# A change to a kernel

A Trainium2 kernel in raw Bass. Each change is traced through the code before it is run; then its result is given, and at the end why.

## The inputs

From the reference program:

~~~python
D_MODEL = 2048
BATCH = 1
SEQ = 512
DEPTH = 1
MEM_LEN = 256
HEAD_DIM = 128
N_CONV_GROUPS = 4
CONV_W = N_CONV_GROUPS * HEAD_DIM
CONV_K = 31
N_FOX_HEADS = 8
FOX_W = N_FOX_HEADS * HEAD_DIM
N_MEM_HEADS = 4
MEM_W = N_MEM_HEADS * HEAD_DIM
MIX_W = CONV_W + FOX_W + MEM_W
Q_BLOCK = 128
EPS = 1e-6
FORGET_BIAS_INIT = 2.0
SPLITS = (
    CONV_W,
    2 * CONV_W,
    3 * CONV_W,
    3 * CONV_W + FOX_W,
    3 * CONV_W + 2 * FOX_W,
    3 * CONV_W + 3 * FOX_W,
    3 * CONV_W + 3 * FOX_W + N_FOX_HEADS,
    3 * CONV_W + 4 * FOX_W + N_FOX_HEADS,
    3 * CONV_W + 4 * FOX_W + N_FOX_HEADS + MEM_W,
)
D_IN = 3 * CONV_W + 4 * FOX_W + N_FOX_HEADS + 2 * MEM_W
CHUNK = 64
MIX_WIDTH = D_MODEL
ATT_WIDTH = MIX_WIDTH // 2
HG_WIDTH = MIX_WIDTH - ATT_WIDTH
ATT_HEAD_DIM = 128
ATT_HEADS = ATT_WIDTH // ATT_HEAD_DIM
ATT_LEFT_CHUNKS = 8
ATT_BAND = ATT_LEFT_CHUNKS + 1
MAX_REL = 128
HG_EXPAND = 128
HG_HEADS = HG_WIDTH // HG_EXPAND
HG_KDIM = HG_EXPAND
def setup_inputs(seed=0):
    out = dict(first_inputs(seed))
    for name, value in second_inputs(seed + 1).items():
        if name != "x":
            out[name + "_2"] = value
    return out
def setup_inputs(seed=0):
    import zlib
    import numpy as np
    out = dict(_drawn_inputs(seed))
    spreads = {}
    factors = {'norm_g': 2.717,
     'mem_norm_g': 8.0,
     'b_f': 52.144,
     'conv_b': 7.751,
     'conv_ln_g': 5.496,
     'conv_ln_b': 8.0,
     'b_ada_2': 5.746,
     'q_norm_g_2': 8.0,
     'k_norm_g_2': 8.0,
     'rel_bias_2': 2.972,
     'lower_bounds_2': 2.842}
    for name, (base, spread) in spreads.items():
        noise = np.random.default_rng([zlib.crc32(name.encode()), seed]).standard_normal(out[name].shape)
        drawn = base * np.exp(spread * noise) if base else spread * noise
        out[name] = __import__('jax').numpy.asarray(drawn.astype(out[name].dtype))
    for name, factor in factors.items():
        out[name] = (out[name] * factor).astype(out[name].dtype)
    return out
~~~

## The kernel

This version passes the check below. Parts that the changes do not touch are left out, as marked.

~~~python
from contextlib import ExitStack
import concourse.bass as bass
from concourse import mybir
ALU = mybir.AluOpType
ACT = mybir.ActivationFunctionType
AX_X = mybir.AxisListType.X
F32 = mybir.dt.float32
F32R = mybir.dt.float32r
BF16 = mybir.dt.bfloat16
U16 = mybir.dt.uint16
P = 128
D = 2048
KT = D // P
S = 512
# ... lines 15 to 27 left out
NATT = 8
# ... lines 29 to 57 left out
TILE0 = {}
_t = 0
for _name, (_n, _w) in PHASES.items():
    TILE0[_name] = _t
# ... lines 62 to 75 left out
        self.sem, self.base, self.per = sem, {}, {}
# ... lines 77 to 84 left out
        self.eng, self.sem, self.n = eng, sem, 0
    def step(self, ins):
        self.n += 1
        ins.then_inc(self.sem, 1)
    def settle(self):
        if self.n:
            self.eng.wait_ge(self.sem, self.n)
# ... lines 92 to 97 left out
def build(nc, wt, ada, bias, xT, memT, pw, cols_d, consts_d, starts_d, masks_d, spill, c_row, cum_rows, out):
    ctx = ExitStack()
    with ctx:
        def sb(name, shape, dt=F32, stack=ctx):
            return stack.enter_context(nc.sbuf_tensor(name, shape, dt))
        def sem(name):
            return ctx.enter_context(nc.semaphore(name))
        act_hi = sb("act_hi", [P, KT, S], F32R)
        act_lo = sb("act_lo", [P, KT, S], F32R)
# ... lines 107 to 109 left out
        Y = sb("Y", [P, KT, S])
        raw = sb("raw", [P, 2, D])
        w_hi = sb("w_hi", [P, 2, D], F32R)
        w_lo = sb("w_lo", [P, 2, D], F32R)
# ... lines 114 to 117 left out
        mod = sb("mod", [P, 48])
# ... lines 119 to 121 left out
        gall = sb("gall", [P, KT])
# ... lines 123 to 126 left out
        ssq_a = sb("ssq_a", [P, S])
        ssq_b = sb("ssq_b", [P, S])
        r1 = sb("r1", [P, S])
        wk = sb("wk", [P, 4, S])
        ones_r = sb("ones_r", [P, P], F32R)
        ones, ident = consts[:, 0:P], consts[:, P:2 * P]
# ... lines 133 to 139 stand in the diff
        with ExitStack() as early:
            mem_raw = sb("mem_raw", [P, KT, MEM], F32, early)
# ... lines 142 to 149 left out
        c_all = sb("c_all", [P, D], F32, first)
        cT = ssq_a
# ... lines 152 to 179 left out
        ps_s = ctx.enter_context(nc.psum_tensor("ps_s", [P, 2, S], F32))
# ... lines 181 to 193 left out
        s_raw = [sem("s_raw0"), sem("s_raw1")]
# ... lines 195 to 199 left out
        w_hi_done = sem("w_hi_done")
        w_split = sem("w_split")
        proj_done = sem("proj_done")
        evac = [sem("evac0"), sem("evac1")]
        mem_split = sem("mem_split")
        moving = sem("moving")
        moving_hi = sem("moving_hi")
# ... lines 207 to 250 left out
        squares_ready = Count(sem("squares_ready"), out1=4)
        squares_added = Count(sem("squares_added"), out1=2)
        residual_tile = Count(sem("residual_tile"), out1=2)
# ... lines 254 to 268 left out
        scores_masked = Count(sem("scores_masked"), hg=1)
        kv_full = Count(sem("kv_full"), hg=2)
# ... lines 271 to 280 stand in the diff
                probsT_ready, value_ready, heads_full, heads_done, gate_in, gate_soft, gate_log, gate_sig,
                side_full, side_free, side_in, ln_ready, ln_soft, ln_log, ln_sig, pw_in, pw_full,
# ... lines 283 to 294 left out
        def tile_no(phase, i, j):
            return PHASES[phase][1] * i + (TILE0[phase] + j)
        def half(phase, i, j):
            return PHASES[phase][1] // 2 * i + (TILE0[phase] + j) // 2
        def slot(phase, j):
            return (TILE0[phase] + j) % 2
        def loop(eng, phase, body, peel=0, head=0, order=None):
            n = PHASES[phase][0]
            def once(i):
                if order is not None:
                    order.again()
                body(i)
                if order is not None:
                    order.settle()
            if order is not None:
                order.settle()
            for i in range(head):
                once(i)
            if n - peel - head > 1:
                with eng.Fori(head, n - peel) as i:
                    once(i)
            else:
                peel = n - head
            for i in range(n - peel, n):
                once(i)
        block = ctx.enter_context(nc.Block())
        @block.sync
        def _(sp):
            sp.dma_start(cols[:, :], cols_d).then_inc(s_cols, 16)
            for k in range(4):
                c = slice(k * S, (k + 1) * S)
                sp.dma_start(raw[:, 0, c], wt[0][:, c]).then_inc(s_first[k], 16)
                sp.dma_start(Y[:, k, :], xT[:, k, :]).then_inc(s_early[k], 16)
            sp.dma_start(raw[:, 1, :], wt[1]).then_inc(s_raw[1], 16)
            sp.dma_start(Y[:, 4:8, :], xT[:, 4:8, :]).then_inc(s_x[1], 16)
            sp.wait_ge(s_credits, 1)
            def load(phase, i, j, ahead=3):
# ... lines 332 to 334 left out
                sp.wait_ge(w_split, t + ahead)
                s = (TILE0[phase] + j + ahead) % 2
                sp.dma_start(raw[:, s, :], wt[t + ahead]).then_inc(s_raw[s], 16)
            load("quad", 0, 0, 2)
            for g in (2, 3):
                sp.dma_start(Y[:, 4 * g:4 * g + 4, :], xT[:, 4 * g:4 * g + 4, :]).then_inc(s_x[g], 16)
# ... lines 341 to 353 left out
            def ada_piece(g, slot):
# ... lines 355 to 358 left out
                sp.dma_start(ada_ring[:, slot, :], ada[g]).then_inc(s_ada[slot], 16)
# ... lines 360 to 376 left out
            def out1(i):
                for j in range(2):
                    load("out1", i, j)
                    ada_ahead("out1", i, j)
                    sp.wait_ge(residual_tile.sem, residual_tile.at("out1", i, j + 1))
                    sp.dma_start(spill[2 * i + j], Y[:, 2 * i + j, :]).then_inc(s_store[j], 16)
# ... lines 383 to 385 left out
            def att(i):
                sp.wait_ge(bias_used.sem, bias_used.at("att", i, 0))
                sp.dma_start(bt[:, :], bias[i]).then_inc(s_bias, 16)
# ... lines 389 to 393 left out
            loop(sp, "hg", lambda i: [load("hg", i, j) for j in range(4)])
# ... lines 395 to 399 left out
            def out2(i):
                for j in range(2):
# ... lines 402 to 404 left out
                    if not (isinstance(i, int) and i == 7):
                        sp.dma_start(stage2[:, j, :], spill[2 * i + (2 + j)]).then_inc(s_stage[j], 16)
            loop(sp, "out2", out2, peel=2)
            for j in range(2):
                sp.wait_ge(s_store[j], 16 * 16)
# ... lines 410 to 426 stand in the diff
                    mm(o, wh, lo[:, k, 0:n], start=False, stop=False)
                    last = mm(o, wl, hi[:, k, 0:n], start=False, stop=at == KT - 1)
                    if at == KT - 1:
                        last.then_inc(proj_done, 1)
                    elif used is not None:
                        last.then_inc(used, 1)
                    if hooks and at in hooks:
                        hooks[at]()
# ... lines 435 to 456 left out
            def quad():
                banks = (ps_s[:, 0, :], ps_s[:, 1, :], ps_t[:, 0, :], ps_t[:, 1, :])
                for k in range(KT):
# ... lines 460 to 462 left out
                    elif n == 0:
                        pe.wait_ge(w_split, TILE0["quad"] + g + 2)
                    pe.wait_ge(moving, 1 + k + 1)
                    if k == KT - 1:
                        side("xnorm", 0, 0, x_sum)
                    for m in range(4):
# ... lines 469 to 473 left out
                        if n == 3 and m == 3:
                            last.then_inc(proj_done, 1)
# ... lines 476 to 490 left out
            def scores(phase, i, t, q, k):
                pe.wait_ge(qk_ready.sem, qk_ready.at(phase, i, 1))
                pe.wait_ge(scores_free.sem, scores_free.at(phase, i, max(t - 1, 0)))
                w = P * (t + 1)
                mm(ps_s[:, t % 2, 0:w], q[:, t * P:(t + 1) * P], k[:, 0:w], start=True, stop=True,
                   skip_group_check=True).then_inc(scores_full.sem, 1)
# ... lines 497 to 562 left out
            def channel_sum(k):
                def body():
                    pe.wait_ge(side_in.sem, side_in.at("gate", 0, k + 1))
                    for c in range(NCONV):
                        last = mm(ps_x[:, :], ones, (Y[:, c, :], qkv[:, c, :])[k], start=c == 0, stop=c == NCONV - 1)
                    return last
                return lambda: side("gate", 0, k, body)
            project("gate", 0, 0, hooks={3: channel_sum(0)})
            project("gate", 0, 1, hooks={3: channel_sum(1)})
            project("gate", 0, 2)
            project("gate", 0, 3, used=x_used)
# ... lines 574 to 579 left out
                        last = mm(bank, pwt[:, c, m * P:(m + 1) * P], qkv[:, c, :], start=c == 0, stop=c == NCONV - 1)
                    last.then_inc(pw_full.sem, 1)
            late = [*range(4, KT), *range(4)]
# ... lines 583 to 590 stand in the diff
                mm(ps_x[:, :], ones, ssq_a[:, :], start=True, stop=False)
                pe.wait_ge(squares_ready.sem, squares_ready.at("out1", 7, 3))
                mm(ps_o[:, :], ones, wk[:, 3, :], start=False, stop=True).then_inc(norm2_sum, 1)
# ... lines 594 to 602 stand in the diff
                steps += [(j, k) for j in range(2) for k in range(LEAD, KT)]
# ... lines 604 to 610 stand in the diff
                    last = mm(ps_p[:, s, :], wl, act_hi[:, k, :], start=False, stop=k == KT - 1)
                    if k == KT - 1:
                        last.then_inc(proj_done, 1)
            def att(i):
                q, k, v = qkv2[:, 0, :], qkv2[:, 1, :], qkv2[:, 2, :]
                def square_sum(j):
# ... lines 617 to 623 stand in the diff
                    sums, scored = {4: lambda: square_sum(1)}, (10, 11, 14)
# ... lines 625 to 631 stand in the diff
                                            13: lambda: turn_probs("att", i, 1, tp2[:, 0, :]),
                                            14: lambda: turn_probs("att", i, 2, tp2[:, 0, :]),
                                            15: lambda: turn_probs("att", i, 3, tp2[:, 0, :])})
                weigh("att", i, 3, qkv2[:, 3, :], tp2[:, 1, :])
            loop(pe, "att", att, head=1)
            def hg(i):
                def level(n):
                    def body():
# ... lines 640 to 646 left out
                        for t in range(QT):
                            c = slice(t * P, (t + 1) * P)
                            moving, o = (right[:, c], ps_s[:, 0, c]) if n == 0 else (
# ... lines 650 to 686 left out
                project("hg", i, 3, hooks={0: level(3), 2: level(4), 4: level(5), 6: level(6), 8: level(7),
                                           9: lambda: turn_value("hg", i, 1, hvT[:, :], QT),
                                           11: chunk_states, 13: within, 15: across},
                        used=h_used if isinstance(i, int) and i == 7 else None)
# ... lines 691 to 699 left out
        def _(act):
# ... lines 701 to 703 left out
            def split(phase, i, j, ahead=1):
                t = tile_no(phase, i, j) + ahead
                if isinstance(t, int) and t >= NTILES:
                    return
                s = (TILE0[phase] + j + ahead) % 2
                act.wait_ge(s_raw[s], 16 * (half(phase, i, j + ahead) + 1))
                act.wait_ge(proj_done, t if not isinstance(t, int) else max(t, 1))
                fn(w_hi[:, s, :], raw[:, s, :], ACT.Copy).then_inc(w_hi_done, 1)
# ... lines 712 to 724 left out
            def sigmoid(phase, i, j, k, src, dst):
                if src is None:
                    act.wait_ge(proj_done, tile_no(phase, i, j) + 2)
# ... lines 728 to 735 left out
            def x_hi(g):
                for k in range(4 * g, 4 * g + 4):
                    if g == 0:
                        act.wait_ge(s_first[k], 16)
                        c = slice(k * S, (k + 1) * S)
                        fn(w_hi[:, 0, c], raw[:, 0, c], ACT.Copy).then_inc(first_hi, 1)
# ... lines 742 to 744 left out
                    fn(act_hi[:, k, :], Y[:, k, :], ACT.Identity, scale=col("norm_g", k)).then_inc(moving_hi, 1)
            def x_squares(g):
                for k in range(4 * g, 4 * g + 4):
                    if k >= 2:
                        act.wait_ge(sq_y if k % 2 else sq_x, k // 2)
                    fn(wk[:, k % 2, :], Y[:, k, :], ACT.Square).then_inc(sqs, 1)
            def mem_highs(g):
                act.wait_ge(s_mem[g], 16)
                for k in range(4 * g, 4 * g + 4):
                    fn(mem_hi[:, k, :], mem_raw[:, k, :], ACT.Identity, scale=col("mem_norm_g", k)).then_inc(mem_high, 1)
# ... lines 755 to 768 left out
            rows(r1[:, :], ps_x[:, :], D, wk[:, 3, :]).then_inc(side_free.sem, 1)
# ... lines 770 to 789 left out
            rows(mem_norm, ps_x[:, 0:MEM], D, mem_total).then_inc(side_free.sem, 1)
# ... lines 791 to 799 left out
            def mem(i):
# ... lines 801 to 804 left out
                fn(mkv[:, 1, i, :], ps_x[:, 0:MEM], ACT.Copy).then_inc(side_free.sem, 1)
            loop(act, "mem", mem, head=1)
            act.wait_ge(proj_done, tile_no("mem", 3, 1) + 2)
            act.wait_ge(s_cum_rows, 16)
            act.dma_start(Y[:, 4:4 + NFOX, :], cum_rows.unsqueeze(0).broadcast_to([P, NFOX, S])).then_inc(s_cum_all, 16)
            act.wait_ge(s_c_row, 16)
            act.dma_start(c_all[:, :], c_row.rearrange("p k -> (p k)").unsqueeze(0).broadcast_to([P, D])).then_inc(
# ... lines 812 to 815 left out
            def memh(i):
# ... lines 817 to 819 left out
                fn(qkv[:, 3, 0:MEM], mkv[:, 1, i, :], ACT.Copy).then_inc(value_ready.sem, 1)
                act.wait_ge(max_ready.sem, max_ready.at("memh", i, 1))
                for t in range(QT):
                    e = fn(tp[:, 0, t * MEM:(t + 1) * MEM], ps_s[:, t // 2, t % 2 * MEM:(t % 2 + 1) * MEM], ACT.Exp,
                           bias=stat[:, 1, t:t + 1], accum_out=stat[:, 2, t:t + 1])
# ... lines 825 to 828 left out
                fn(stat[:, 4, 0:1], one_c, ACT.Copy).then_inc(exp_done.sem, 1)
                for j in range(MT):
                    act.wait_ge(probsT_full.sem, probsT_full.at("memh", i, j + 1))
                    fn(tp[:, 1, j * S:(j + 1) * S], ps_t[:, j, :], ACT.Copy).then_inc(probsT_ready.sem, 1)
# ... lines 833 to 839 left out
            fn(cn[:, :, :].rearrange("p t h -> p (t h)"), ps_x[:, 0:QT * NFOX], ACT.Copy).then_inc(side_free.sem, 1)
            def exps(phase, i, t, pr):
                act.wait_ge(max_ready.sem, max_ready.at(phase, i, t + 1))
                e = pr[:, CAUSAL[t]:CAUSAL[t] + P * (t + 1)]
                fn(e, e, ACT.Exp, bias=stat[:, 1, t:t + 1], accum_out=stat[:, 2, t:t + 1]).then_inc(exp_done.sem, 1)
            def probsT(phase, i, j, pt):
# ... lines 846 to 848 left out
                fn(pt[:, CAUSAL_T[j]:CAUSAL_T[j] + n], ps_t[:, j % 2, 0:n], ACT.Identity, scale=scale).then_inc(
                    probsT_ready.sem, 1)
            def value_out(phase, i, j, dst):
                act.wait_ge(proj_done, tile_no(phase, i, j) + 2)
                o.step(fn(dst, ps_p[:, slot(phase, j), :], ACT.Copy))
                o.settle()
                act.sem_inc(evac[slot(phase, j)], 1)
                act.sem_inc(value_ready.sem, 1)
            def value_turned(phase, i, k, dst):
                act.wait_ge(side_full.sem, side_full.at(phase, i, k))
                fn(dst, ps_x[:, :], ACT.Copy).then_inc(side_free.sem, 1)
# ... lines 860 to 888 left out
            def ln_silu(channels):
                for c in (*channels, channels[-1] + 1):
                    if c <= channels[-1]:
                        softplus(qkv[:, c, :], Y[:, c, :]).then_inc(ln_soft.sem, 1)
# ... lines 893 to 902 left out
            def y_hi(order_):
                for k in order_:
                    fn(act_hi[:, k, :], Y[:, k, :], ACT.Copy).then_inc(moving_hi, 1)
            act.wait_ge(heads_done.sem, heads_done.at("fox", 7, 1))
            for k in range(4, KT):
                act.wait_ge(x_used, k + 1) if k < KT - 1 else act.wait_ge(proj_done, tile_no("out1", 0, 0) + 1)
                y_hi([k])
            conv_gate(3)
            split("out1", 0, 0)
# ... lines 912 to 914 left out
            def squares(i, j):
                act.wait_ge(residual_tile.sem, residual_tile.at("out1", i, j + 1))
                act.wait_ge(squares_added.sem, squares_added.at("out1", i, j))
                y, s = Y[:, 2 * i + j, :], j % 2
# ... lines 919 to 921 left out
            def out1(i):
                if not (isinstance(i, int) and i == 0):
                    split("out1", i, 0)
# ... lines 925 to 936 stand in the diff
            o.step(fn(wk[:, 2, :], ps_o[:, :], ACT.Ln, scale=1.0 / D, bias=col("eps_square")))
            o.settle()
            fn(wk[:, 2, :], wk[:, 2, :], ACT.Exp, scale=-0.5).then_inc(norm2_rows.sem, 1)
            for k in range(KT):
                if k == 2:
                    act.wait_ge(side_full.sem, side_full.at("norm2", 0, 1))
                    o.step(fn(r1[:, :], ps_x[:, :], ACT.Ln, scale=1.0 / D, bias=eps_c))
                    o.settle()
# ... lines 945 to 957 stand in the diff
                    if j == 0:
                        act.wait_ge(heads_done.sem, heads_done.at("att", i, 0))
                    src = ps_p[:, slot("att", j), :]
                    if isinstance(i, int) and j == 0:
                        src = qkv2[:, 0, :]
                        o.step(fn(src, ps_p[:, slot("att", j), :], ACT.Copy))
                        o.settle()
                        act.sem_inc(evac[slot("att", j)], 1)
                    o.step(fn(wk[:, 0, :], src, ACT.Square))
                    o.settle()
                    fn(sq2_hi[:, :], wk[:, 0, :], ACT.Copy).then_inc(squares_hi.sem, 1)
                def norm_rows(j):
                    act.wait_ge(side_full.sem, side_full.at("att", i, j + 1))
                    o.step(fn(wk[:, 1, :], ps_x[:, :], ACT.Ln, scale=1.0 / P, bias=eps_c))
                    o.settle()
# ... lines 973 to 979 stand in the diff
                    norm(0)
                    split("att", i, 1)
# ... lines 982 to 986 left out
                    exps("att", i, t, tp2[:, 0, :])
                value_out("att", i, 2, qkv2[:, 2, :])
                split("att", i, 3)
                exps("att", i, 3, tp2[:, 0, :])
# ... lines 991 to 995 left out
            def hg(i):
                split("hg", i, 0)
                act.wait_ge(proj_done, tile_no("hg", i, 0) + 2)
                softplus(wk[:, 1, :], ps_p[:, slot("hg", 0), :]).then_inc(gate_soft.sem, 1)
# ... lines 1000 to 1006 left out
                fn(hd[:, 0, :], wk[:, 0, :], ACT.Ln, scale=hcol[:, 1, bass.ds(i, 1)],
                   bias=hcol[:, 2, bass.ds(i, 1)]).then_inc(forget_log.sem, 1)
# ... lines 1009 to 1022 left out
                fn(hkn[:, :, :].rearrange("p t d -> p (t d)"), ps_x[:, :], ACT.Copy).then_inc(side_free.sem, 1)
# ... lines 1024 to 1029 left out
                if isinstance(i, int):
                    for k in range(KT - 1):
                        act.wait_ge(h_used, k + 1)
                        fn(act_hi[:, k, :], Y[:, k, :], ACT.Copy).then_inc(moving_hi, 1)
# ... lines 1034 to 1036 left out
                fn(sq3_hi[:, :], wk[:, 0, :], ACT.Copy).then_inc(squares_hi.sem, 1)
                if isinstance(i, int):
                    act.wait_ge(proj_done, tile_no("hg", i, 3) + 2)
                    softplus(wk[:, 2, :], ps_p[:, slot("hg", 3), :]).then_inc(gate_soft.sem, 1)
# ... lines 1041 to 1046 left out
                fn(ssq_a[:, :], ssq_a[:, :], ACT.Exp, scale=-0.5).then_inc(rms_rows.sem, 1)
# ... lines 1048 to 1051 left out
            act.wait_ge(proj_done, tile_no("out2", 0, 0) + 1)
            act.wait_ge(heads_done.sem, heads_done.at("hg", 7, 1))
            fn(act_hi[:, KT - 1, :], Y[:, KT - 1, :], ACT.Copy).then_inc(moving_hi, 1)
            def out2(i):
                if not (isinstance(i, int) and i == 0):
                    split("out2", i, 0)
                split("out2", i, 1)
            loop(act, "out2", out2, peel=1, head=1)
        @block.vector
        def _(dve):
            o = Order(dve, own["dve"])
            tt, ts, stt = dve.tensor_tensor, dve.tensor_scalar, dve.scalar_tensor_tensor
# ... lines 1064 to 1066 left out
            def split(phase, i, j, ahead=1):
                t = tile_no(phase, i, j) + ahead
                if isinstance(t, int) and t >= NTILES:
                    return
# ... lines 1071 to 1084 stand in the diff
                dve.wait_ge(gate_sig.sem, gate_sig.at(phase, i, k))
            dve.wait_ge(s_credits, 1)
            dve.wait_ge(s_cols, 16)
            def x_lo(g):
                for k in range(4 * g, 4 * g + 4):
                    if g == 0:
                        dve.wait_ge(first_hi, k + 1)
                        c = slice(k * S, (k + 1) * S)
                        last = tt(w_lo[:, 0, c], raw[:, 0, c], w_hi[:, 0, c].bitcast(F32), ALU.subtract)
                        last.then_inc(first_split, 1)
                    dve.wait_ge(moving_hi, 1 + k + 1)
                    stt(act_lo[:, k, :], Y[:, k, :], col("norm_g", k), act_hi[:, k, :].bitcast(F32), ALU.mult,
                        ALU.subtract).then_inc(moving, 1)
                if g == 0:
                    dve.wait_ge(first_split, 4)
                    dve.sem_inc(w_split, 1)
                    dve.sem_inc(w_hi_done, 1)
# ... lines 1102 to 1114 left out
            def log_sigmoid_z(phase, i, k, z, dst):
                dve.wait_ge(gate_soft.sem, gate_soft.at(phase, i, k))
                stt(dst, z, 0.0, dst, ALU.min, ALU.subtract).then_inc(gate_log.sem, 1)
                dve.wait_ge(gate_sig.sem, gate_sig.at(phase, i, k))
            def mem_lows(g):
                for k in range(4 * g, 4 * g + 4):
                    dve.wait_ge(mem_high, k + 1)
                    dve.wait_ge(mem_sq, k + 1)
                    stt(mem_lo[:, k, :], mem_raw[:, k, :], col("mem_norm_g", k), mem_hi[:, k, :].bitcast(F32), ALU.mult,
                        ALU.subtract).then_inc(mem_split, 1)
# ... lines 1125 to 1142 left out
            tt(hcol[:, 4, :], l1, hcol[:, 0, :], ALU.subtract).then_inc(conv_in, 1)
            banks = (ps_s[:, 0, :], ps_s[:, 1, :], ps_t[:, 0, :], ps_t[:, 1, :])
            dve.wait_ge(side_free.sem, side_free.at("xnorm", 0, 1))
            for n in range(2):
                dve.wait_ge(quad_done, 2 * n + 1)
                gate_z("quad", 0, n + 1, banks[2 * n], wk[:, 1, :])
                dve.wait_ge(proj_done, 5) if n else dve.wait_ge(quad_done, 2)
# ... lines 1150 to 1155 left out
            def conv(i):
# ... lines 1157 to 1159 left out
                dve.wait_ge(proj_done, tile_no("conv", i, 0) + 2)
# ... lines 1161 to 1167 left out
                dve.wait_ge(proj_done, tile_no("conv", i, 1) + 2)
# ... lines 1169 to 1172 left out
            dve.wait_ge(evac[slot("conv", 1)], half("conv", 1, 1) + 2)
# ... lines 1174 to 1185 left out
            dve.wait_ge(proj_done, tile_no("flog", 0, 0) + 2)
# ... lines 1187 to 1197 left out
            dve.tensor_tensor_scan(cT[0:NFOX, :], wk[0:NFOX, 3, :], wk[0:NFOX, 2, :], 0.0, ALU.mult,
                                   ALU.add).then_inc(side_in.sem, 1)
            def mem_value(i):
                s0 = slot("mem", 0)
                dve.wait_ge(proj_done, tile_no("mem", i, 0) + 2)
# ... lines 1203 to 1212 left out
            stt(c_act[:, :], col("c_2", 0, KT), 0.0, c_act[:, :], ALU.min, ALU.subtract).then_inc(gate_log.sem, 1)
# ... lines 1214 to 1293 left out
            def ada_step(phase, i, j):
                per, g0 = ADA_PER[phase], ADA_G0[phase]
                for n in range(sum(ADA_AT[phase][:j]), sum(ADA_AT[phase][:j + 1])):
                    w = ada_ring[:, n % 2, :]
                    dve.wait_ge(s_ada[n % 2], 8 * per * i + 16 * ((g0 + n) // 2 + 1))
                    dve.tensor_tensor_reduce(
                        out=w, in0=w, in1=c_all[:, n % 2 * ADA_PIECE:(n % 2 + 1) * ADA_PIECE], scale=1.0, scalar=0.0,
                        op0=ALU.mult, op1=ALU.add, accum_out=halves[:, n:n + 1]).then_inc(ada_used, 1)
# ... lines 1302 to 1311 left out
            def fox(i):
# ... lines 1313 to 1315 left out
                dve.wait_ge(proj_done, tile_no("fox", i, 0) + 2)
                do(stt(qkv[:, 0, :], ps_p[:, slot("fox", 0), :], SCALE, r1[:, :], ALU.mult, ALU.mult))
                dve.sem_inc(evac[slot("fox", 0)], 1)
# ... lines 1319 to 1322 left out
                dve.wait_ge(proj_done, tile_no("fox", i, 1) + 2)
                do(tt(qkv[:, 1, :], ps_p[:, slot("fox", 1), :], r1[:, :], ALU.mult))
                dve.sem_inc(evac[slot("fox", 1)], 1)
# ... lines 1326 to 1339 left out
                tt(Y[:, 4 + i, :], ps_o[:, :], wk[:, 3, :], ALU.mult).then_inc(heads_done.sem, 1)
# ... lines 1341 to 1344 left out
            def conv_gate(j):
                dve.wait_ge(proj_done, tile_no("gate", 0, j) + 2)
                gate_z("gate", 0, j + 1, ps_p[:, slot("gate", j), :], wk[:, 1, :])
                dve.sem_inc(evac[slot("gate", j)], 1)
# ... lines 1349 to 1369 left out
            def ln_silu(channels):
                for c in (*channels, channels[-1] + 1):
                    if c <= channels[-1]:
                        dve.wait_ge(ln_soft.sem, ln_soft.at("gate", 0, c + 1))
                        stt(qkv[:, c, :], Y[:, c, :], 0.0, qkv[:, c, :], ALU.min, ALU.subtract).then_inc(ln_log.sem, 1)
# ... lines 1375 to 1386 left out
            def y_lo(order_):
                for k in order_:
                    lows[0] += 1
                    dve.wait_ge(moving_hi, 1 + KT + lows[0])
                    tt(act_lo[:, k, :], Y[:, k, :], act_hi[:, k, :].bitcast(F32), ALU.subtract).then_inc(moving, 1)
# ... lines 1392 to 1403 left out
            do(tt(hcol[:, 5, :], hcol[:, 3, :], hcol[:, 4, :], ALU.add))
            do(dve.reciprocal(hcol[:, 5, :], hcol[:, 5, :]))
            do(tt(hcol[:, 0, :], hcol[:, 3, :], hcol[:, 5, :], ALU.mult))
            do(ts(hcol[:, 1, :], hcol[:, 0, :], -1.0, 1.0, ALU.mult, ALU.add))
            do(ts(hcol[:, 2, :], hcol[:, 0, :], LB_LEAST, None, ALU.max))
            do(ts(gall[:, :], mod[:, KT:2 * KT], 1.0, None, ALU.add))
            do(tt(gall[:, :], gall[:, :], col("norm_g_2", 0, KT), ALU.mult))
            tt(c_act[:, :], col("final_g", 0, KT), col("final_g", 0, KT), ALU.mult).then_inc(gain_square, 1)
            do(tt(gall[:, :], gall[:, :], col("final_g", 0, KT), ALU.mult))
            do(ts(hcol[:, 6, 0:1], col("q_norm_g_2"), SCALE, None, ALU.mult))
            def out1(i):
                for j in range(2):
                    s = slot("out1", j)
# ... lines 1417 to 1422 stand in the diff
                    o.settle()
# ... lines 1424 to 1447 stand in the diff
                dve.wait_ge(squares_hi.sem, squares_hi.at(phase, i, j + 1))
                tt(lo, wk[:, 0, :], hi.bitcast(F32), ALU.subtract).then_inc(side_in.sem, 1)
            def att(i):
                def normed(j, gcol):
                    dve.wait_ge(rms_rows.sem, rms_rows.at("att", i, j + 1))
                    s = slot("att", j)
                    if isinstance(i, int) and j == 0:
                        do(stt(qkv2[:, j, :], qkv2[:, j, :], gcol, wk[:, 1, :], ALU.mult, ALU.mult))
                    else:
                        do(stt(qkv2[:, j, :], ps_p[:, s, :], gcol, wk[:, 1, :], ALU.mult, ALU.mult))
# ... lines 1458 to 1460 left out
                def add_bias(t, e):
                    w = P * (t + 1)
                    n = min(w, 2 * P)
                    if w > n:
# ... lines 1465 to 1471 stand in the diff
                    square_lo("att", i, 0, sq2_hi[:, :], sq2_lo[:, :])
                    split("att", i, 1)
# ... lines 1474 to 1484 left out
                dve.wait_ge(max_ready.sem, max_ready.at("att", i, 4))
# ... lines 1486 to 1489 left out
                dve.wait_ge(heads_full.sem, heads_full.at("att", i, 1))
                tt(Y[:, i, :], ps_o[:, :], wk[:, 3, :], ALU.mult).then_inc(heads_done.sem, 1)
            loop(dve, "att", att, head=1, order=o)
            o.settle()
            o.again()
            do(dve.memset(hA[:, :, :], 0.0))
# ... lines 1496 to 1502 stand in the diff
                square_lo("hg", i, 0, sq3_hi[:, :], sq3_lo[:, :])
                y2_lo(range(11, KT - 1))
                s, t = slot("hg", 3), tile_no("out2", 0, 1)
                w = slot("out2", 1)
                dve.wait_ge(gate_soft.sem, gate_soft.at("hg", i, 3))
                stt(wk[:, 2, :], ps_p[:, s, :], 0.0, wk[:, 2, :], ALU.min, ALU.subtract).then_inc(gate_log.sem, 1)
                dve.wait_ge(s_raw[w], 16 * (half("out2", 0, 1) + 1))
                dve.wait_ge(proj_done, t)
                dve.tensor_copy(w_hi[:, w, :], raw[:, w, :]).then_inc(w_hi_done, 1)
                dve.wait_ge(rms_rows.sem, rms_rows.at("hg", i, 1))
                do(stt(wk[:, 0, :], ps_o[:, :], col("hg_norm_g_2"), ssq_a[:, :], ALU.mult, ALU.mult))
# ... lines 1514 to 1516 left out
                tt(Y[:, 8 + i, :], wk[:, 0, :], wk[:, 3, :], ALU.mult).then_inc(heads_done.sem, 1)
                dve.wait_ge(w_hi_done, t + 2)
                tt(w_lo[:, w, :], raw[:, w, :], w_hi[:, w, :].bitcast(F32), ALU.subtract).then_inc(w_split, 1)
            def hg(i):
# ... lines 1521 to 1532 left out
                dve.tensor_tensor_scan(hb[:, :], starts[:, :], hd[:, 0, :], 0.0, ALU.mult, ALU.add).then_inc(decay_ready.sem, 1)
                dve.wait_ge(decay_ready.sem, decay_ready.at("hg", i, 1))
                def diff(n):
# ... lines 1536 to 1540 left out
                    tt(blocks(hd[:, n % 2, :], width), b, r, ALU.subtract).then_inc(level_diff.sem, 1)
# ... lines 1542 to 1589 left out
                tt(Y[:, 8 + i, :], wk[:, 2, :], wk[:, 3, :], ALU.mult).then_inc(heads_done.sem, 1)
# ... lines 1591 to 1595 left out
            def out2(i):
                for j in range(2):
# ... lines 1598 to 1604 left out
                    dve.wait_ge(proj_done, tile_no("out2", i, j) + 2)
# ... lines 1606 to 1612 left out
        def _(pool):
# ... lines 1614 to 1619 left out
            pool.sem_inc(s_raw[0], 16)
# ... lines 1621 to 1630 left out
            for k in range(KT):
# ... lines 1632 to 1639 left out
                else:
# ... lines 1641 to 1643 left out
                    o.step(tt(mem_total, mem_total, mem_norm, ALU.add))
                    o.settle()
                    pool.sem_inc(mem_added, 1)
            def out1(i):
                for j in range(1 if isinstance(i, int) and i == 7 else 2):
                    pool.wait_ge(squares_ready.sem, squares_ready.at("out1", i, 2 * j + 2))
                    o.step(tt(ssq_a[:, :], ssq_a[:, :], wk[:, j, :], ALU.add))
                    o.step(tt(ssq_b[:, :], ssq_b[:, :], wk[:, 2 + j, :], ALU.add))
# ... lines 1652 to 1661 stand in the diff
                    if n == 0:
                        pool.wait_ge(side_full.sem, side_full.at("hg", i, 0))
                        o.step(tt(hkd[:, :], hk[:, :], hd[:, 0, :], ALU.mult))
# ... lines 1665 to 1688 left out
def kernel(**inputs):
# ... lines 1690 to 1751 left out
    bias = np.empty((NATT, P, 2 * P + 1), np.float32)
# ... lines 1753 to 1779 left out
~~~

## The check

Each version is built for the chip and then run in the instruction-level simulator with its race detector on. The run must end, and the outputs must be finite and agree with the reference within bounds. A version can fail by a data race, a semaphore race, a deadlock, NaN or inf, wrong values, a read of memory that it has not written, or a refusal by the build. The simulator fills memory that was never written with NaN and refuses most reads of bytes that still belong to an earlier tile.

## Change 1, to the kernel above

~~~diff
--- before.py
+++ after.py
@@ -133,7 +133,7 @@
         causal_b = masks[:, 0, :]
         def col(name, k=0, n=1):
             return cols[:, COLS[name][0] + k:COLS[name][0] + k + n]
-        h_ring = ((wk[:, 0, :], ssq_a[:, :]), (wk[:, 1, :], wk[:, 3, :]))
+        h_ring = (wk[:, 0, :], wk[:, 1, :], ssq_a[:, :], wk[:, 3, :])
         one_c, eps_c = col("one"), col("eps")
         mkv = sb("mkv", [P, 2, NMEMH, MEM])
         ada_ring = mkv[:, :, :, :].rearrange("p a h m -> p a (h m)")
@@ -271,10 +271,13 @@
         states_ready = Count(sem("states_ready"), hg=1)
         s_out = sem("s_out")
         s_starts = sem("s_starts")
-        h_full = sem("h_full")
         x_used = sem("x_used")
         h_used = sem("h_used")
-        h_odd = sem("h_odd")
+        o_used = sem("o_used")
+        quarter_hi = sem("quarter_hi")
+        quarter_split = sem("quarter_split")
+        half_hi = sem("half_hi")
+        half_split = sem("half_split")
         credited = [w_hi_done, w_split, proj_done, *evac, moving, moving_hi] + [
             c.sem for c in (
                 qk_ready, scores_full, scores_free, max_ready, exp_done, probs_ready, probsT_full,
@@ -410,17 +413,21 @@
         @block.tensor
         def _(pe):
             mm = pe.matmul
-            def project(phase, i, j, hi=act_hi, lo=act_lo, n=S, order=range(KT), hooks=None, use=None, used=None):
+            def project(phase, i, j, hi=act_hi, lo=act_lo, n=S, order=range(KT), hooks=None, use=None, used=None,
+                        halved=False):
                 s = slot(phase, j)
-                pe.wait_ge(w_split, tile_no(phase, i, j) + 2)
+                if halved:
+                    pe.wait_ge(half_split, 1)
+                else:
+                    pe.wait_ge(w_split, tile_no(phase, i, j) + 2)
                 pe.wait_ge(evac[s], half(phase, i, j) + 1)
                 for at, k in enumerate(order):
                     if use == "y":
                         pe.wait_ge(moving, 1 + KT + at + 1)
-                    elif use == "h":
-                        pe.wait_ge(h_odd, at // 2 + 1) if at % 2 else pe.wait_ge(moving, 1 + 2 * KT + at // 2 + 1)
+                    elif halved and at == KT // 2:
+                        pe.wait_ge(w_split, tile_no(phase, i, j) + 2)
                     elif use == "y2":
-                        pe.wait_ge(moving, 1 + 2 * KT + KT // 2 + at + 1)
+                        pe.wait_ge(moving, 1 + 3 * KT + at + 1)
                     wh, wl = w_hi[:, s, k * P:(k + 1) * P], w_lo[:, s, k * P:(k + 1) * P]
                     o = ps_p[:, s, 0:n]
                     mm(o, wh, hi[:, k, 0:n], start=at == 0, stop=False)
@@ -583,8 +590,11 @@
             def out1(i):
                 first = isinstance(i, int) and i == 0
                 project("out1", i, 0, order=late, use="y", hooks={10: pointwise} if first else None)
-                project("out1", i, 1, order=late, use="y")
-            loop(pe, "out1", out1, head=1)
+                if isinstance(i, int) and i == 7:
+                    project("out1", i, 1, used=o_used)
+                else:
+                    project("out1", i, 1, order=late, use="y")
+            loop(pe, "out1", out1, head=1, peel=1)
             def both_sums():
                 pe.wait_ge(squares_added.sem, squares_added.at("out1", 7, 1))
                 mm(ps_o[:, :], ones, ssq_b[:, :], start=True, stop=False)
@@ -594,9 +604,9 @@
                 pe.wait_ge(squares_ready.sem, squares_ready.at("out1", 7, 4))
                 return mm(ps_x[:, :], ones, wk[:, 1, :], start=False, stop=True)
             side("norm2", 0, 0, both_sums)
-            LEAD = 10
+            LEAD = 13
             def first_pair():
-                pe.wait_ge(w_split, tile_no("att", 0, 1) + 2)
+                pe.wait_ge(w_split, tile_no("att", 0, 0) + 2)
                 for j in range(2):
                     pe.wait_ge(evac[slot("att", j)], half("att", 0, j) + 1)
                 steps = [(j, k) for k in range(LEAD) for j in range(2)]
@@ -604,7 +614,11 @@
                 for j, k in steps:
                     s = slot("att", j)
                     if j == 0:
-                        pe.wait_ge(h_odd, k // 2 + 1) if k % 2 else pe.wait_ge(moving, 1 + 2 * KT + k // 2 + 1)
+                        pe.wait_ge(moving, 1 + 2 * KT + k + 1)
+                    elif k == 12:
+                        pe.wait_ge(w_split, tile_no("att", 0, 1) + 2)
+                    elif k % 4 == 0:
+                        pe.wait_ge(quarter_split, k // 4 + 1)
                     wh, wl = w_hi[:, s, k * P:(k + 1) * P], w_lo[:, s, k * P:(k + 1) * P]
                     mm(ps_p[:, s, :], wh, act_hi[:, k, :], start=k == 0, stop=False)
                     mm(ps_p[:, s, :], wh, act_lo[:, k, :], start=False, stop=False)
@@ -617,7 +631,7 @@
                     side("att", i, j, sum_rows(sq2_hi[:, :], sq2_lo[:, :], "att", i, j))
                 if isinstance(i, int):
                     first_pair()
-                    sums, scored = {1: lambda: square_sum(0), 6: lambda: square_sum(1)}, (11, 12, 15)
+                    sums, scored = {3: lambda: square_sum(0), 9: lambda: square_sum(1)}, (13, 14, 15)
                 else:
                     project("att", i, 0)
                     project("att", i, 1, hooks={4: lambda: square_sum(0)})
@@ -625,7 +639,8 @@
                 project("att", i, 2, hooks={**sums,
                                             scored[0]: lambda: scores("att", i, 0, q, k),
                                             scored[1]: lambda: scores("att", i, 1, q, k),
-                                            scored[2]: lambda: scores("att", i, 2, q, k)})
+                                            scored[2]: lambda: scores("att", i, 2, q, k)},
+                        halved=isinstance(i, int))
                 project("att", i, 3, hooks={1: lambda: scores("att", i, 3, q, k),
                                             4: lambda: turn_value("att", i, 2, v, QT),
                                             12: lambda: turn_probs("att", i, 0, tp2[:, 0, :]),
@@ -925,12 +940,21 @@
                     squares(i, -1)
                 split("out1", i, 1)
                 squares(i, 0)
+                if isinstance(i, int) and i == 7:
+                    w = slot("att", 1)
+                    act.wait_ge(s_raw[w], 16 * (half("att", 0, 1) + 1))
+                    for q in range(3):
+                        act.wait_ge(o_used, 4 * q + 4)
+                        c = slice(q * S, (q + 1) * S)
+                        fn(w_hi[:, w, c], raw[:, w, c], ACT.Copy).then_inc(quarter_hi, 1)
             act.wait_ge(gain_square, 1)
             o.step(fn(c_act[:, :], c_act[:, :], ACT.Ln, bias=eps_c))
             o.settle()
             o.step(fn(c_act[:, :], c_act[:, :], ACT.Exp, scale=0.5))
-            loop(act, "out1", out1, head=1, order=o)
+            loop(act, "out1", out1, head=1, peel=1, order=o)
             squares(8, -1)
+            act.wait_ge(proj_done, tile_no("out1", 7, 1) + 2)
+            fn(w_hi[:, slot("att", 1), 3 * S:4 * S], raw[:, slot("att", 1), 3 * S:4 * S], ACT.Copy).then_inc(w_hi_done, 1)
             o.settle()
             o.again()
             act.wait_ge(norm2_sum, 1)
@@ -945,13 +969,7 @@
                     act.sem_inc(side_free.sem, 1)
                     o.step(fn(r1[:, :], r1[:, :], ACT.Exp, scale=-0.5))
                 act.wait_ge(norm2_tiles.sem, norm2_tiles.at("norm2", 0, k + 1))
-                h = h_ring[k % 2][k // 2 % 2]
-                if k % 2 == 0:
-                    fn(act_hi[:, k, :], h, ACT.Identity, bias=mod[:, k:k + 1]).then_inc(moving_hi, 1)
-                else:
-                    o.step(fn(h, h, ACT.Identity, bias=mod[:, k:k + 1]))
-                    o.settle()
-                    fn(act_hi[:, k, :], h, ACT.Copy).then_inc(h_full, 1)
+                fn(act_hi[:, k, :], h_ring[k % 4], ACT.Identity, bias=mod[:, k:k + 1]).then_inc(moving_hi, 1)
             def att(i):
                 def norm(j):
                     act.wait_ge(proj_done, tile_no("att", i, j) + 2)
@@ -973,7 +991,11 @@
                     act.sem_inc(side_free.sem, 1)
                     fn(wk[:, 1, :], wk[:, 1, :], ACT.Exp, scale=-0.5).then_inc(rms_rows.sem, 1)
                 if isinstance(i, int):
-                    split("att", i, 1)
+                    w = slot("att", 2)
+                    act.wait_ge(s_raw[w], 16 * (half("att", 0, 2) + 1))
+                    act.wait_ge(proj_done, tile_no("att", 0, 0) + 2)
+                    fn(w_hi[:, w, 0:D // 2], raw[:, w, 0:D // 2], ACT.Copy).then_inc(half_hi, 1)
+                    fn(w_hi[:, w, D // 2:D], raw[:, w, D // 2:D], ACT.Copy).then_inc(w_hi_done, 1)
                     norm(0)
                 else:
                     split("att", i, 0)
@@ -1071,14 +1093,9 @@
                 s = (TILE0[phase] + j + ahead) % 2
                 dve.wait_ge(w_hi_done, t + 2)
                 tt(w_lo[:, s, :], raw[:, s, :], w_hi[:, s, :].bitcast(F32), ALU.subtract).then_inc(w_split, 1)
-            def split_whole(phase, i, j, ahead=1):
-                t = tile_no(phase, i, j) + ahead
-                s = (TILE0[phase] + j + ahead) % 2
-                dve.wait_ge(s_raw[s], 16 * (half(phase, i, j + ahead) + 1))
-                dve.wait_ge(proj_done, t)
-                dve.tensor_copy(w_hi[:, s, :], raw[:, s, :]).then_inc(w_hi_done, 1)
-                dve.wait_ge(w_hi_done, t + 2)
-                tt(w_lo[:, s, :], raw[:, s, :], w_hi[:, s, :].bitcast(F32), ALU.subtract).then_inc(w_split, 1)
+            def split_part(s, c, done, n, count):
+                dve.wait_ge(done, n)
+                tt(w_lo[:, s, c], raw[:, s, c], w_hi[:, s, c].bitcast(F32), ALU.subtract).then_inc(count, 1)
             def log_sigmoid(phase, i, j, k, dst):
                 dve.wait_ge(gate_soft.sem, gate_soft.at(phase, i, k))
                 stt(dst, ps_p[:, slot(phase, j), :], 0.0, dst, ALU.min, ALU.subtract).then_inc(gate_log.sem, 1)
@@ -1417,6 +1434,9 @@
                     if not (isinstance(i, int) and i + j == 0):
                         split("out1", i, j)
                     ada_step("out1", i, j)
+                    if isinstance(i, int) and i + j == 8:
+                        for q in range(3):
+                            split_part(slot("att", 1), slice(q * S, (q + 1) * S), quarter_hi, q + 1, quarter_split)
                     dve.wait_ge(proj_done, tile_no("out1", i, j) + 2)
                     dve.wait_ge(s_stage[j], 16 * i + 16)
                     o.step(tt(Y[:, 2 * i + j, :], ps_p[:, s, :], stage1[:, j, :], ALU.add))
@@ -1424,24 +1444,28 @@
                     dve.sem_inc(evac[s], 1)
                     dve.sem_inc(residual_tile.sem, 1)
                 ada_out("out1", i)
-            loop(dve, "out1", out1, head=1, order=o)
+            loop(dve, "out1", out1, head=1, peel=1, order=o)
             o.settle()
             o.again()
-            split_whole("att", 0, 0)
+            split_part(slot("att", 1), slice(3 * S, 4 * S), w_hi_done, tile_no("att", 0, 1) + 2, w_split)
             dve.wait_ge(norm2_rows.sem, norm2_rows.at("norm2", 0, 1))
-            def h_lo(k):
-                dve.wait_ge(moving_hi, 1 + 2 * KT + k // 2 + 1)
-                stt(act_lo[:, k, :], h_ring[0][k // 2 % 2], mod[:, k:k + 1], act_hi[:, k, :].bitcast(F32), ALU.add,
-                    ALU.subtract).then_inc(moving, 1)
-            for k in range(KT):
+            def h_scaled(k):
                 if k == 1:
                     dve.wait_ge(side_full.sem, side_full.at("norm2", 0, 1))
                 if k >= 4:
-                    dve.wait_ge(h_odd, k // 2 - 1) if k % 2 else dve.wait_ge(moving, 1 + 2 * KT + k // 2 - 1)
-                stt(h_ring[k % 2][k // 2 % 2], Y[:, k, :], gall[:, k:k + 1], wk[:, 2, :], ALU.mult, ALU.mult).then_inc(
+                    dve.wait_ge(moving, 1 + 2 * KT + k - 3)
+                stt(h_ring[k % 4], Y[:, k, :], gall[:, k:k + 1], wk[:, 2, :], ALU.mult, ALU.mult).then_inc(
                     norm2_tiles.sem, 1)
-                if k % 2:
-                    h_lo(k - 1)
+            def h_lo(k):
+                dve.wait_ge(moving_hi, 1 + 2 * KT + k + 1)
+                stt(act_lo[:, k, :], h_ring[k % 4], mod[:, k:k + 1], act_hi[:, k, :].bitcast(F32), ALU.add,
+                    ALU.subtract).then_inc(moving, 1)
+            h_scaled(0)
+            h_scaled(1)
+            for k in range(KT):
+                h_lo(k)
+                if k + 2 < KT:
+                    h_scaled(k + 2)
             for j in range(2):
                 dve.wait_ge(s_store[j], 16 * 8)
             def square_lo(phase, i, j, hi, lo):
@@ -1465,7 +1489,8 @@
                         o.step(ts(e[:, 0:w - n], ps_s[:, t % 2, 0:w - n], bt[:, 2 * P:2 * P + 1], None, ALU.add))
                     return tt(e[:, w - n:w], ps_s[:, t % 2, w - n:w], bt[:, 2 * P - n:2 * P], ALU.add)
                 if isinstance(i, int):
-                    split("att", i, 1)
+                    split_part(slot("att", 2), slice(0, D // 2), half_hi, 1, half_split)
+                    split_part(slot("att", 2), slice(D // 2, D), w_hi_done, tile_no("att", 0, 2) + 2, w_split)
                     square_lo("att", i, 0, sq2_hi[:, :], sq2_lo[:, :])
                 else:
                     split("att", i, 0)
@@ -1496,7 +1521,7 @@
             dve.wait_ge(s_starts, 16)
             def y2_lo(tiles):
                 for k in tiles:
-                    dve.wait_ge(moving_hi, 1 + 2 * KT + KT // 2 + k + 1)
+                    dve.wait_ge(moving_hi, 1 + 3 * KT + k + 1)
                     tt(act_lo[:, k, :], Y[:, k, :], act_hi[:, k, :].bitcast(F32), ALU.subtract).then_inc(moving, 1)
             def last_head(i):
                 y2_lo(range(11))
@@ -1652,10 +1677,6 @@
                     o.settle()
                     pool.sem_inc(squares_added.sem, 1)
             loop(pool, "out1", out1, peel=1, order=o)
-            for n in range(KT // 2):
-                pool.wait_ge(h_full, n + 1)
-                tt(act_lo[:, 2 * n + 1, :], h_ring[1][n % 2], act_hi[:, 2 * n + 1, :].bitcast(F32),
-                   ALU.subtract).then_inc(h_odd, 1)
             def hg(i):
                 for n in range(NLEV):
                     pool.wait_ge(level_exps.sem, level_exps.at("hg", i, n + 1))
~~~

### Trace

1. Hunks in order.
 - `h_ring` becomes a flat ring of four: wk0, wk1, ssq_a, wk3.
 - `h_full` and `h_odd` go. `o_used`, `quarter_hi`, `quarter_split`, `half_hi` and `half_split` come.
 - `project` gains `halved`; the y2 base moves to `1 + 3 * KT`.
 - PE peels out1 trip 7 and signals `o_used`. `first_pair` gets LEAD 13 and new waits. Hooks move to 3, 9, 13, 14, 15, and att tile 2 is `halved`.
 - ACT copies att tile 1 into `w_hi` in quarters and att tile 2 in halves. Its norm2 loop writes every `act_hi` tile directly.
 - DVE replaces `split_whole` with `split_part` and takes every `act_lo` h tile. `y2_lo` is rebased.
 - Pool loses its odd-tile loop.

2. Numbering. Let T = `tile_no("att",0,0)`. Then out1 (7,0) is T-2, out1 (7,1) is T-1, and att tiles 0, 1, 2 are T, T+1, T+2. T-1 and T+1 share slot s1; T-2, T and T+2 share s0. The credited semaphores start at 1, so "tile t done" reads as t+2.

3. Does a quarter overwrite `w_hi` s1 while T-1 still reads it? PE runs `project("out1", i, 1, used=o_used)` in order 0..15, and the last matmul of each k below 15 increments `o_used`. ACT waits for 4, 8, 12 before writing columns 0:512, 512:1024, 1024:1536, which are k 0-3, 4-7, 8-11. The last quarter waits `proj_done` T+1, which is T-1 done. The Trainium skill's tensor-engine page says matmuls complete in program order, so each count covers the earlier reads. `w_lo` is written after `quarter_hi`, hence after the same reads.

4. Dropping `use="y"` for T-1 removes the `moving` waits. Earlier trips, starting with `project("out1", i, 0, order=late, use="y")`, waited for all 16, so the operands are ready.

5. Is raw s1 loaded with T+1 by then? `load("out1",7,0)` loads tile T+1 after `w_split >= T+1`, which is T-1 split. ACT waits `16 * (half("att", 0, 1) + 1)`, the same form as the ordinary split. DVE reads raw after `quarter_hi`, so it inherits that wait.

6. Can trip 7 lock up? ACT does split T, then `squares(7,0)`, which needs `residual_tile` from DVE j=0, then the quarters. DVE j=0 splits T-1 and posts the residual with no new wait. DVE j=1 splits T (ACT issued that before the squares), then waits `quarter_hi` 1..3. These need `o_used` 4, 8, 12; PE needs only T-1's split and an evacuation from trip 6. DVE then waits `proj_done`, and PE finishes without it. The guard `i + j == 8` is true only at (7,1), since i is an integer only at 0 and 7. The chain has no cycle.

7. Counts for T+1. The first three quarters do not touch `w_hi_done`; the fourth raises it to T+3. DVE waits `tile_no("att",0,1) + 2` = T+3, then raises `w_split` to T+3. PE waits quarters 1, 2, 3 at k = 0, 4, 8 and T+3 at k = 12. LEAD 13 keeps k = 12 in the interleaved part, so k 13-15 follow that wait. SP refills raw s1 with T+3 on `w_split >= T+3`. Is that safe against the reads of quarters 0-2? They are earlier on DVE, whose queue the skill's PSUM page calls strict FIFO, and ACT's reads precede DVE's through `quarter_hi` and `w_hi_done`.

8. The `first_pair` start now waits only T+2, which is T split by `split("out1",7,1)`. For j=0, every k waits `moving >= 1+2*KT+k+1`. Each j=1 step follows j=0 with the same k: interleaved up to 12, then (0,13..15), then (1,13..15). T's `proj_done` increment therefore precedes T+1's.

9. The ring by hand. `h_scaled(0)` writes wk0. Pool last read it before `squares_added`, which PE waits for before `norm2_sum`; that leads to `norm2_rows`. `h_scaled(1)` writes wk1 after `side_full`, so PE's `both_sums` read is done. `h_scaled(2)` writes ssq_a, also read for ps_x; the same wait covers it. `h_scaled(3)` writes wk3, whose matmul carries `norm2_sum`. `h_scaled(4)` waits `1+2*KT+1`, which is `h_lo(0)`; that had waited `moving_hi`, so ACT's read is over too. `h_scaled(15)` waits for the twelfth, `h_lo(11)`, of the same slot 3.

10. Can this loop stall? ACT k needs `norm2_tiles` k+1; DVE posts tiles 0 and 1 before `h_lo(0)`, and tile k+2 after `h_lo(k)`. ACT at k=2 needs `side_full`, which PE posts without h. It advances. The value is the same: hi rounds h+mod, and lo is h+mod-hi.

11. The removed odd branch had `o.settle()`. Is the pending r1 `Exp` at k=2 left loose? It stays counted in `o`, and `loop(act, "att", att, head=1, order=o)` runs `order.settle()` on that count before its first `order.again()`. The readers of r1 after this are among left-out lines, so nothing is claimed on them beyond that settle.

12. Removed waits: Pool's `h_full`, and `h_odd` on PE and DVE. Pool's first printed wait in hg is `level_exps`, well after. ACT's `norm(0)` rewrites wk0 after `proj_done` T+2, which needed all 16 `moving` increments, hence all ring reads.

13. Rebase. x, y and h give 16 each to `moving` and `moving_hi`, so y2 starts at 1+48. `use == "y2"` and `y2_lo` both read `1 + 3 * KT`. They agree.

14. Halves of T+2 in s0. ACT waits `proj_done` T+2 (T done), writes k 0-7, then k 8-15, reaching `w_hi_done` T+4. DVE waits `half_hi` 1, then T+4, and posts `half_split` and `w_split` T+4. PE waits `half_split` at the start and T+4 at `at == 8`. SP's refill waits T+4. ACT does both halves before `norm(0)`, and neither needs PE beyond T.

15. Hooks. `square_sum(0)` at 3 needs DVE `square_lo`, after the two split parts; these need ACT only. The T+4 wait at 8 comes from before `square_lo`. `square_sum(1)` at 9 needs the norm of tile 1, already projected. Scores at 13-15 need `qk_ready`, and t=2 needs the first scores freed by DVE; none looks to a later PE step. The middle of the ACT and DVE att bodies is left out.

16. Weighing. No count disagreed, and no write met an unfinished read. The riskiest new access is the quarter write into `w_hi` s1 under a running projection, closed by `act.wait_ge(o_used, 4 * q + 4)`. Remaining doubt lies in left-out lines. The forecast is a pass.

Verdict before the run: it passes the check (chance of passing: 84 in 100).

### Result

The version passed the check. It also gave the right result on a Trainium2 chip.

## Why change 1 passed

A near version failed with a data race:

~~~text
RaceCondition: Single-core race (core 0)
READ(raw) without proper synchronization with prior op WRITE(raw) that updates s_raw0 to 656, but this READ only waited on s_raw0 >= 640. The prior op is SDMA packets on HWDGE queue of SP (qSPDynamicHW) engines 0,1,2,3,4,5,6,7,8,9,10,11,12,13,14,15 (#228 on engine 0).
Prior Instruction I-422 :  SP DMACopy out=[dt.float32@raw_set:[[4096, 128], [1, 2048]], R64[SP_bcreg0_lo:SP_bcreg0_hi]] in=[dt.float32@wt_dram_set:R[SP_tmp_420][[2048, 128], [1, 2048]], R64[SP_bcreg0_lo:SP_bcreg0_hi]] queue=qSPDynamicHW mode=Copy oob_is_err=True cce_op=AluOpType.bypass single_packet=False ant_dge_precooked=True  update:S[s_raw0]+=16
[cut]
~~~

From that version to this one (the hunks that bear on the fault; 3 others are left out):

~~~diff
--- before.py
+++ after.py
@@ -991,8 +992,9 @@
                     fn(wk[:, 1, :], wk[:, 1, :], ACT.Exp, scale=-0.5).then_inc(rms_rows.sem, 1)
                 if isinstance(i, int):
-                    act.wait_ge(s_raw[0], 16 * (half("att", 0, 2) + 1))
+                    w = slot("att", 2)
+                    act.wait_ge(s_raw[w], 16 * (half("att", 0, 2) + 1))
                     act.wait_ge(proj_done, tile_no("att", 0, 0) + 2)
-                    fn(w_hi[:, 0, 0:D // 2], raw[:, 0, 0:D // 2], ACT.Copy).then_inc(half_hi, 1)
-                    fn(w_hi[:, 0, D // 2:D], raw[:, 0, D // 2:D], ACT.Copy).then_inc(w_hi_done, 1)
+                    fn(w_hi[:, w, 0:D // 2], raw[:, w, 0:D // 2], ACT.Copy).then_inc(half_hi, 1)
+                    fn(w_hi[:, w, D // 2:D], raw[:, w, D // 2:D], ACT.Copy).then_inc(w_hi_done, 1)
                     norm(0)
                 else:
@@ -1446,5 +1448,5 @@
             o.settle()
             o.again()
-            split_part(1, slice(3 * S, 4 * S), w_hi_done, tile_no("att", 0, 1) + 2, w_split)
+            split_part(slot("att", 1), slice(3 * S, 4 * S), w_hi_done, tile_no("att", 0, 1) + 2, w_split)
             dve.wait_ge(norm2_rows.sem, norm2_rows.at("norm2", 0, 1))
             def h_scaled(k):
@@ -1488,6 +1490,6 @@
                     return tt(e[:, w - n:w], ps_s[:, t % 2, w - n:w], bt[:, 2 * P - n:2 * P], ALU.add)
                 if isinstance(i, int):
-                    split_part(0, slice(0, D // 2), half_hi, 1, half_split)
-                    split_part(0, slice(D // 2, D), w_hi_done, tile_no("att", 0, 2) + 2, w_split)
+                    split_part(slot("att", 2), slice(0, D // 2), half_hi, 1, half_split)
+                    split_part(slot("att", 2), slice(D // 2, D), w_hi_done, tile_no("att", 0, 2) + 2, w_split)
                     square_lo("att", i, 0, sq2_hi[:, :], sq2_lo[:, :])
                 else:
~~~

The place most easily broken is the buffer index of the tiles split in parts. Load, wait, copy and matmul must use the same slot of `raw`, `w_hi` and `w_lo`, and which slot follows from `TILE0["att"]`.

The code decides this: `slot` returns `(TILE0[phase] + j) % 2`, and `half` gives the matching count. This version takes both from `att`, as in `w = slot("att", 2)` and `act.wait_ge(s_raw[w], ...)`.

The near version wrote slot 0 for att tile 2, and slot 1 for DVE's last quarter of att tile 1. Both are right only for an even `TILE0["att"]`; `PHASES` is left out. The message's 640 is 16 * 40, so `half("att", 0, 2)` is 39. With an odd start, which the fix implies, att starts at tile 77, att 1 is tile 78 in slot 0, and att 2 is tile 79 in slot 1.

The reader is likely the ACT half copy, which waits on `s_raw[0]` and reads `raw[:, 0, ...]`; the message does not name it. Slot 0's next load, tile 80, lifts `s_raw0` to 656. SP issues it at `w_split >= 80`, which DVE's last quarter supplies, so nothing holds it behind that read. Here the halves read slot 1, whose refill waits `w_split >= 81`, the increment after both halves.

The trace in hindsight. The forecast was right. Steps 2, 5, 7 and 14 decided it: they pair each tile with its buffer and hold each refill behind the split that empties it. Their slots are names, s0 and s1; the parity of `TILE0["att"]` was never computed, although that is where the near version broke. The closing step called the write under `o_used` riskiest. Steps 11 and 15 leaned on left-out lines, and the pass leaves no failure there in this run. The chip result was also right.

To carry over. When a change splits a double-buffered tile by hand, compute the parity of its tile number, and check that the semaphore, its count, the buffer read and the refill's wait all belong to that same slot.
